# Differential attention output: sub-layer RMS norm computed token-major inside the PV bank, with the head norms taken out of the shared norm numbering

A Trainium2 kernel in raw Bass, reviewed for correctness before it was run.

## The reference

~~~python
import math
import jax, jax.numpy as jnp
from jax import lax
import numpy as np
D_MODEL = 1024
BATCH = 1
SEQ = 512
DEPTH = 2
N_MIXERS = 2
N_SSM_LAYERS = (DEPTH + 1) // 2
N_ATTN_LAYERS = DEPTH // 2
SSM_EXPAND = 2
D_INNER = SSM_EXPAND * D_MODEL
SSM_HEAD_DIM = 64
SSM_HEADS = D_INNER // SSM_HEAD_DIM
SSM_GROUPS = 8
SSM_STATE = 128
SSM_CONV = 4
SSM_CHUNK = 128
SSM_CONV_DIM = D_INNER + 2 * SSM_GROUPS * SSM_STATE
SSM_IN_DIM = 2 * D_INNER + 2 * SSM_GROUPS * SSM_STATE + SSM_HEADS
ATTN_HEAD_DIM = 64
ATTN_HEADS = D_MODEL // (2 * ATTN_HEAD_DIM)
ATTN_V_DIM = 2 * ATTN_HEAD_DIM
Q_BLOCK = 128
D_FF = 2816
FFN_CONV = 3
RMS_EPS = 1e-6
kernel_name = "hybrid_ssd_diffattn_convffn"
def rmsnorm(x, g):
    xf = x.astype(jnp.float32)
    y = xf * lax.rsqrt(jnp.mean(xf * xf, axis=-1, keepdims=True) + RMS_EPS)
    return (y * g.astype(jnp.float32)).astype(x.dtype)
def causal_dwconv(x, w, b):
    k_w = w.shape[0]
    s = x.shape[1]
    xp = jnp.pad(x, ((0, 0), (k_w - 1, 0), (0, 0)))
    y = xp[:, 0:s] * w[0]
    for k in range(1, k_w):
        y = y + xp[:, k:k + s] * w[k]
    return y + b
def ssd_chunked(xh, dA, Bm, Cm):
    b, s, h, p = xh.shape
    g, n = Bm.shape[2], Bm.shape[3]
    r = h // g
    l = SSM_CHUNK
    c = s // l
    x = xh.reshape(b, c, l, g, r, p)
    A = dA.reshape(b, c, l, g, r).transpose(0, 1, 3, 4, 2)
    Bc = Bm.reshape(b, c, l, g, n)
    Cc = Cm.reshape(b, c, l, g, n)
    A_cs = jnp.cumsum(A, axis=-1)
    causal = jnp.tril(jnp.ones((l, l), dtype=bool))
    seg = A_cs[..., :, None] - A_cs[..., None, :]
    L = jnp.exp(jnp.where(causal, seg, -jnp.inf))
    CB = jnp.einsum('bclgn,bcsgn->bcgls', Cc, Bc)
    y_diag = jnp.einsum('bcgls,bcgrls,bcsgrp->bclgrp', CB, L, x)
    decay = jnp.exp(A_cs[..., -1:] - A_cs)
    states = jnp.einsum('bcsgn,bcgrs,bcsgrp->bcgrpn', Bc, decay, x)
    chunk_decay = jnp.exp(A_cs[..., -1])
    def step(carry, inp):
        st, dec = inp
        return carry * dec[..., None, None] + st, carry
    init = jnp.zeros_like(states[:, 0])
    _, prev = lax.scan(step, init, (states.transpose(1, 0, 2, 3, 4, 5),
                                    chunk_decay.transpose(1, 0, 2, 3)))
    prev = prev.transpose(1, 0, 2, 3, 4, 5)
    y_off = jnp.einsum('bclgn,bcgrpn,bcgrl->bclgrp', Cc, prev, jnp.exp(A_cs))
    return (y_diag + y_off).reshape(b, s, h, p)
def mamba2_mixer(u, w_in, conv_w, conv_b, dt_bias, A_log, D_skip, norm_g, w_out):
    b, s, _ = u.shape
    f32 = jnp.float32
    proj = jnp.einsum('bsd,de->bse', u, w_in)
    z, xBC, dt = jnp.split(proj, [D_INNER, D_INNER + SSM_CONV_DIM], axis=-1)
    xBC = jax.nn.silu(causal_dwconv(xBC, conv_w, conv_b))
    xs, Bm, Cm = jnp.split(xBC, [D_INNER, D_INNER + SSM_GROUPS * SSM_STATE], axis=-1)
    xs = xs.reshape(b, s, SSM_HEADS, SSM_HEAD_DIM).astype(f32)
    Bm = Bm.reshape(b, s, SSM_GROUPS, SSM_STATE).astype(f32)
    Cm = Cm.reshape(b, s, SSM_GROUPS, SSM_STATE).astype(f32)
    dt = jax.nn.softplus(dt.astype(f32) + dt_bias.astype(f32))
    A = -jnp.exp(A_log.astype(f32))
    y = ssd_chunked(xs * dt[..., None], dt * A, Bm, Cm)
    y = y + xs * D_skip.astype(f32)[:, None]
    y = y.reshape(b, s, D_INNER) * jax.nn.silu(z.astype(f32))
    yg = y.reshape(b, s, SSM_GROUPS, D_INNER // SSM_GROUPS)
    yg = yg * lax.rsqrt(jnp.mean(yg * yg, axis=-1, keepdims=True) + RMS_EPS)
    y = yg.reshape(b, s, D_INNER) * norm_g.astype(f32)
    return jnp.einsum('bse,ed->bsd', y.astype(u.dtype), w_out)
def alibi_slopes(h):
    return jnp.exp2(-8.0 * jnp.arange(1, h + 1, dtype=jnp.float32) / h)
def diff_attention(u, w_qkv, lq1, lk1, lq2, lk2, subln_g, w_out, lambda_init):
    b, s, _ = u.shape
    f32 = jnp.float32
    H, dh = ATTN_HEADS, ATTN_HEAD_DIM
    qkv = jnp.einsum('bsd,de->bse', u, w_qkv)
    q, k, v = jnp.split(qkv, 3, axis=-1)
    q = q.reshape(b, s, H, 2, dh)
    k = k.reshape(b, s, H, 2, dh)
    v = v.reshape(b, s, H, ATTN_V_DIM)
    lam = (jnp.exp(jnp.sum(lq1.astype(f32) * lk1.astype(f32)))
           - jnp.exp(jnp.sum(lq2.astype(f32) * lk2.astype(f32))) + lambda_init)
    scale = dh ** -0.5
    slopes = alibi_slopes(H)
    kpos = jnp.arange(s)
    n_blk = s // Q_BLOCK
    def block(i):
        start = i * Q_BLOCK
        qb = lax.dynamic_slice_in_dim(q, start, Q_BLOCK, axis=1)
        sc = jnp.einsum('bqhtd,bkhtd->bhtqk', qb, k).astype(f32) * scale
        qpos = start + jnp.arange(Q_BLOCK)
        dist = (qpos[:, None] - kpos[None, :]).astype(f32)
        bias = -slopes[:, None, None, None] * dist
        sc = jnp.where(dist >= 0, sc + bias, -jnp.inf)
        pr = jax.nn.softmax(sc, axis=-1)
        a = pr[:, :, 0] - lam * pr[:, :, 1]
        return jnp.einsum('bhqk,bkhe->bqhe', a.astype(v.dtype), v)
    out = lax.map(block, jnp.arange(n_blk))
    out = out.transpose(1, 0, 2, 3, 4).reshape(b, s, H, ATTN_V_DIM)
    out = rmsnorm(out, subln_g) * (1.0 - lambda_init)
    return jnp.einsum('bse,ed->bsd', out.reshape(b, s, H * ATTN_V_DIM), w_out)
def conv_ffn(u, w_up, conv_w, conv_b, w_down):
    h = jnp.einsum('bsd,df->bsf', u, w_up)
    h = causal_dwconv(h, conv_w, conv_b)
    gate, up = jnp.split(h, 2, axis=-1)
    return jnp.einsum('bsf,fd->bsd', jax.nn.silu(gate) * up, w_down)
def setup_inputs(seed: int = 0) -> dict:
    key = jax.random.key(seed)
    ks = jax.random.split(key, 24)
    f32 = jnp.float32
    def nrm(k, shape, scale):
        return jax.random.normal(k, shape, f32) * scale
    NS, NA = N_SSM_LAYERS, N_ATTN_LAYERS
    dt0 = jnp.exp(jax.random.uniform(ks[4], (NS, SSM_HEADS), f32, math.log(1e-3), math.log(1e-1)))
    return {
        "x": nrm(ks[0], (BATCH, SEQ, D_MODEL), 1.0),
        "ssm_w_in": nrm(ks[1], (NS, D_MODEL, SSM_IN_DIM), D_MODEL ** -0.5),
        "ssm_conv_w": nrm(ks[2], (NS, SSM_CONV, SSM_CONV_DIM), SSM_CONV ** -0.5),
        "ssm_conv_b": nrm(ks[3], (NS, SSM_CONV_DIM), 0.02),
        "ssm_dt_bias": dt0 + jnp.log(-jnp.expm1(-dt0)),
        "ssm_A_log": jnp.log(jax.random.uniform(ks[5], (NS, SSM_HEADS), f32, 1.0, 16.0)),
        "ssm_D": 1.0 + nrm(ks[6], (NS, SSM_HEADS), 0.1),
        "ssm_norm_g": 1.0 + nrm(ks[7], (NS, D_INNER), 0.1),
        "ssm_w_out": nrm(ks[8], (NS, D_INNER, D_MODEL), D_INNER ** -0.5),
        "attn_w_qkv": nrm(ks[9], (NA, D_MODEL, 3 * D_MODEL), D_MODEL ** -0.5),
        "attn_lambda_q1": nrm(ks[10], (NA, ATTN_HEAD_DIM), 0.1),
        "attn_lambda_k1": nrm(ks[11], (NA, ATTN_HEAD_DIM), 0.1),
        "attn_lambda_q2": nrm(ks[12], (NA, ATTN_HEAD_DIM), 0.1),
        "attn_lambda_k2": nrm(ks[13], (NA, ATTN_HEAD_DIM), 0.1),
        "attn_subln_g": 1.0 + nrm(ks[14], (NA, ATTN_V_DIM), 0.1),
        "attn_w_out": nrm(ks[15], (NA, D_MODEL, D_MODEL), D_MODEL ** -0.5),
        "norm_mix_pre": 1.0 + nrm(ks[16], (DEPTH, D_MODEL), 0.1),
        "norm_mix_post": 1.0 + nrm(ks[17], (DEPTH, D_MODEL), 0.1),
        "norm_ffn_pre": 1.0 + nrm(ks[18], (DEPTH, D_MODEL), 0.1),
        "norm_ffn_post": 1.0 + nrm(ks[19], (DEPTH, D_MODEL), 0.1),
        "ffn_w_up": nrm(ks[20], (DEPTH, D_MODEL, 2 * D_FF), D_MODEL ** -0.5),
        "ffn_conv_w": nrm(ks[21], (DEPTH, FFN_CONV, 2 * D_FF), FFN_CONV ** -0.5),
        "ffn_conv_b": nrm(ks[22], (DEPTH, 2 * D_FF), 0.02),
        "ffn_w_down": nrm(ks[23], (DEPTH, D_FF, D_MODEL), D_FF ** -0.5),
    }
def reference(x, ssm_w_in, ssm_conv_w, ssm_conv_b, ssm_dt_bias, ssm_A_log, ssm_D, ssm_norm_g,
              ssm_w_out, attn_w_qkv, attn_lambda_q1, attn_lambda_k1, attn_lambda_q2,
              attn_lambda_k2, attn_subln_g, attn_w_out, norm_mix_pre, norm_mix_post,
              norm_ffn_pre, norm_ffn_post, ffn_w_up, ffn_conv_w, ffn_conv_b, ffn_w_down):
    for i in range(DEPTH):
        j = i // N_MIXERS
        hn = rmsnorm(x, norm_mix_pre[i])
        if i % N_MIXERS == 0:
            m = mamba2_mixer(hn, ssm_w_in[j], ssm_conv_w[j], ssm_conv_b[j], ssm_dt_bias[j],
                             ssm_A_log[j], ssm_D[j], ssm_norm_g[j], ssm_w_out[j])
        else:
            lambda_init = 0.8 - 0.6 * math.exp(-0.3 * i)
            m = diff_attention(hn, attn_w_qkv[j], attn_lambda_q1[j], attn_lambda_k1[j],
                               attn_lambda_q2[j], attn_lambda_k2[j], attn_subln_g[j],
                               attn_w_out[j], lambda_init)
        x = x + rmsnorm(m, norm_mix_post[i])
        hn = rmsnorm(x, norm_ffn_pre[i])
        f = conv_ffn(hn, ffn_w_up[i], ffn_conv_w[i], ffn_conv_b[i], ffn_w_down[i])
        x = x + rmsnorm(f, norm_ffn_post[i])
    return x
_drawn_inputs = setup_inputs
def setup_inputs(seed=0):
    import zlib
    import numpy as np
    out = dict(_drawn_inputs(seed))
    spreads = {}
    factors = {}
    for name, (base, spread) in spreads.items():
        noise = np.random.default_rng([zlib.crc32(name.encode()), seed]).standard_normal(out[name].shape)
        drawn = base * np.exp(spread * noise) if base else spread * noise
        out[name] = __import__('jax').numpy.asarray(drawn.astype(out[name].dtype))
    for name, factor in factors.items():
        out[name] = (out[name] * factor).astype(out[name].dtype)
    return out
~~~

## The kernel before

This version passed the check below.

Parts that the change does not touch are left out, as marked.

~~~python
import math
from contextlib import ExitStack, contextmanager
import numpy as np
import concourse.bass as bass
from concourse import mybir
F32 = mybir.dt.float32
F32R = mybir.dt.float32r
ALU = mybir.AluOpType
ACT = mybir.ActivationFunctionType
AX = mybir.AxisListType
P = 128
S = 512
NB = S // P
D = 1024
KC = D // P
DI = 2 * D
YC = DI // P
NG, HG, HD = 8, 4, 64
HS = NG * HG
SSM_T, FFN_T = 4, 3
NH, DH = 8, 64
DFF = 2816
FC = DFF // P
HU = FC // 2
UW = HU * P
EPS = 1e-6
QUAD = 32
LAMBDA_INIT = 0.8 - 0.6 * math.exp(-0.3 * 1)
MASKED = -1e30
NORM0 = 0
SSM0 = NORM0 + 8 * KC
SSMW = 4 * (SSM_T + 1) + 4
FFN0 = SSM0 + NG * SSMW
FFNW = 2 * (FFN_T + 1)
SUBLN = FFN0 + 2 * FC * FFNW
DTB = SUBLN + 1
ALOG = DTB + 1
NPAR = ALOG + 1
class Phase:
    def __init__(self, units, chunks, width, kind, prev):
        self.units, self.chunks, self.width, self.kind, self.prev = units, chunks, width, kind, prev
        self.U0 = prev.U0 + prev.units if prev else 0
# ... lines 43 to 57 left out
class Chain:
    def __init__(self, sem):
        self.sem, self.n, self.dyn = sem, 0, 0
    def __call__(self, ins):
        ins.then_inc(self.sem, 1)
        self.n += 1
    def value(self):
        return self.n + self.dyn
    @contextmanager
# ... lines 67 to 73 left out
def trunk(nc, x_in, w_mix, w_sout, w_up0, w_dn0, w_qkv, w_aout, w_up1, w_dn1, params, lam_in, out):
    ctx = ExitStack()
    with ctx:
        MIX, SOUT, UP0, DN0, QKV, AOUT, UP1, DN1 = PH = phases()
        dram_of = dict(zip(PH, (w_mix, w_sout, w_up0, w_dn0, w_qkv, w_aout, w_up1, w_dn1)))
        def sb(name, shape, dt=F32, scope=ctx):
            return scope.enter_context(nc.sbuf_tensor(name, shape, dt))
        def sem(name):
            return ctx.enter_context(nc.semaphore(name))
# ... lines 83 to 85 left out
        w_hi = sb("w_hi", [P, 2, UW], F32R)
        w_lo = sb("w_lo", [P, 2, UW], F32R)
        sb("lead_out", [P, 72])
        par = sb("par", [P, NPAR])
        lam_v = sb("lam_v", [P, 4 * DH])
        lam_p = sb("lam_p", [P, 2 * DH])
        lam_s = sb("lam_s", [P, 8])
        gsub = sb("gsub", [P, 1])
        slopes = sb("slopes", [P, NH])
        eps = sb("eps", [P, 1])
        ident = sb("ident", [P, P])
        ones = sb("ones", [P, P])
        mean_rows = sb("mean_rows", [P, 3, QUAD])
        root = sb("root", [P, NB])
        root_rows = sb("root_rows", [P, P])
        spare = sb("spare", [P, 1])
        rcol = sb("rcol", [P, NB])
        sb("lead_norm", [P, 952])
        r_pre = sb("r_pre", [P, S])
        ssq = sb("ssq", [P, S])
        sq = sb("sq", [P, 2, S])
        with ExitStack() as lap:
            first_raw = sb("first_raw", [P, 4, KC * P], scope=lap)
        hn_lo = sb("hn_lo", [P, KC, S], F32R)
        with ExitStack() as lap:
            mbuf = sb("mbuf", [P, KC, S], scope=lap)
        hn_hi = sb("hn_hi", [P, KC, S], F32R)
        with ExitStack() as lap:
            sq_all = sb("sq_all", [P, KC, S], scope=lap)
        with ExitStack() as ssm:
# ... lines 116 to 168 left out
        with ExitStack() as att:
            o_hi = sb("o_hi", [P, NH, S], F32R, scope=att)
            o_lo = sb("o_lo", [P, NH, S], F32R, scope=att)
            qT = sb("qT", [P, 2, S], scope=att)
            kT = sb("kT", [P, 2, S], scope=att)
            vT = sb("vT", [P, 2, S], scope=att)
            vtok = sb("vtok", [P, 2, NB, P], scope=att)
            dist_i = sb("dist_i", [P, S], mybir.dt.int32, scope=att)
            dist = sb("dist", [P, S], scope=att)
            sc = sb("sc", [P, 2, 2, S], scope=att)
            pr = sb("pr", [P, 2, 2, S], scope=att)
            at = sb("at", [P, NB, S], scope=att)
            aT = sb("aT", [P, NB, S], scope=att)
            ob = sb("ob", [P, S], scope=att)
            on = sb("on", [P, S], scope=att)
            with ExitStack() as lap:
                osq = sb("osq", [P, S], scope=lap)
                nmx = sb("nmx", [P, 2, 2], scope=lap)
                den = sb("den", [P, 2, 2], scope=lap)
                cf = sb("cf", [P, 2, 2], scope=lap)
            ay_hi, ay_lo = sb("ay_hi", [P, 2, KC * P], F32R, scope=att), sb("ay_lo", [P, 2, KC * P], F32R, scope=att)
            ax_hi, ax_lo = sb("ax_hi", [P, 2, KC * P], F32R, scope=att), sb("ax_lo", [P, 2, KC * P], F32R, scope=att)
        bank = [ctx.enter_context(nc.psum_tensor(f"bank{i}", [P, S], F32)) for i in range(2)]
        b_norm = ctx.enter_context(nc.psum_tensor("b_norm", [P, S], F32))
        b_x = ctx.enter_context(nc.psum_tensor("b_x", [P, 2, S], F32))
        b_cb = ctx.enter_context(nc.psum_tensor("b_cb", [P, S], F32))
        b_y = ctx.enter_context(nc.psum_tensor("b_y", [P, 2, S], F32))
        scores_in = (b_x, b_y)
        b_tr, b_pv = b_cb, b_norm
        scratch = nc.dram_tensor("scratch", [2, HS, S], F32).ap()
# ... lines 199 to 227 left out
            sem("btok_ready"), sem("skip_ready"), sem("col_ready"), sem("seg_ready"), sem("seg_exp"))
        xw_ready, cbm_ready, prev_ready, m_ready, cs_ready = (
            sem("xw_ready"), sem("cbm_ready"), sem("prev_ready"), sem("m_ready"), sem("cs_ready"))
        y_gated, ysq_ready, ysq_added, y_normed = (
            sem("y_gated"), sem("ysq_ready"), sem("ysq_added"), sem("y_normed"))
        yhi_ready, ylo_ready = sem("yhi_ready"), sem("ylo_ready")
        table_in = sem("table_in")
        gate_ready, hb_ready, hhi_ready, hlo_ready = (
            sem("gate_ready"), sem("hb_ready"), sem("hhi_ready"), sem("hlo_ready"))
        s_ready, s_taken, mx_ready, p_ready, a_ready, tr_ready, tr_copied = (
            sem("s_ready"), sem("s_taken"), sem("mx_ready"), sem("p_ready"),
            sem("a_ready"), sem("tr_ready"), sem("tr_copied"))
        pv_ready, ob_ready, on_ready, ohi_ready, olo_ready = (
            sem("pv_ready"), sem("ob_ready"), sem("on_ready"), sem("ohi_ready"), sem("olo_ready"))
        lam_dots, lam_exps, dist_made = sem("lam_dots"), sem("lam_exps"), sem("dist_made")
        ch = Chain(dve_done)
        N_CONST = 19
        MIX_CHAIN = 4 * (SSM_T - 1) + 6
        ATT_CHAIN = 2 * (4 * 3)
        order = ["pre0", "group"] + ["post1", "pre1", "post2", "pre2", "head"] + ["post3", "pre3", "post4"]
        norm_no, turn_no, n, k = {}, {}, 0, 0
        for name in order:
            norm_no[name], turn_no[name] = n, k
            n += {"group": NG, "head": NH}.get(name, 2 if name.startswith("post") else 1)
            k += {"group": NG, "head": NH}.get(name, 0 if name.startswith("post") else 1)
        squares0 = {"pre0": 0, **{f"post{b}": KC + (KC - 2) * (b - 1) for b in range(1, 5)}}
        added0 = {"pre0": 0, **{f"post{b}": KC - 1 + (KC - 2) * (b - 1) for b in range(1, 5)}}
        def gain(layer, kind, m):
            c = NORM0 + (layer * 4 + kind) * KC + m
            return par[:, c:c + 1]
        def col(c):
            return par[:, bass.ds(c, 1)]
        WIDE = (UP0, QKV, UP1)
        def slot_of(ph, j):
            return (ph.U0 + j) % 2
        def halves_of(ph, j, first=False):
            if first and ph in WIDE and j < 4:
# ... lines 265 to 299 left out
        def load_unit(sp, ph, j, rep):
# ... lines 301 to 310 left out
            elif not (isinstance(j, int) and ph.U0 + j < 2):
                sp.wait_ge(lo_made, ph.U0 + j - 1)
            sp.dma_start(raw[:, slot, 0:ph.width], dram_of[ph][j]).then_inc(raw_in[slot], 16)
        def made_at(ph, j):
            k = PH.index(ph) + 1
# ... lines 316 to 320 left out
        def split_hi(act, ph, j, rep):
# ... lines 322 to 325 left out
            if ph is AOUT and first and j in (2, 3):
                act.wait_ge(unit_done, QKV.U0 + 4)
            elif ph is AOUT and first and j in (4, 5):
                act.wait_ge(unit_done, U - 3)
# ... lines 330 to 339 left out
            nc.scalar.activation(halves_of(ph, j if own else rep, own or first and j < 4)[0], raw_of(ph, rep, first and j < 4),
                                 ACT.Copy).then_inc(hi_made, 1)
        def split_lo(pool, ph, j, rep):
            hi, lo = halves_of(ph, rep, ph is AOUT and isinstance(j, int))
            pool.wait_ge(hi_made, ph.U0 + j + 1)
            nc.gpsimd.tensor_tensor(lo, raw[:, slot_of(ph, rep), 0:ph.width], hi.bitcast(F32),
                                    ALU.subtract).then_inc(lo_made, 1)
        def split_lo_dve(dve, ph, j, rep=None):
            rep = j if rep is None else rep
# ... lines 349 to 351 left out
            nc.vector.tensor_tensor(lo, raw_of(ph, rep, first), hi.bitcast(F32),
                                    ALU.subtract).then_inc(lo_made, 1)
        def ahead(split, eng, ph, j, rep=None):
            if isinstance(j, int) and j >= ph.units:
# ... lines 356 to 371 left out
        def wait_up_bank(pe, ph, j):
            pv = ph.prev
            if isinstance(j, int) and j in (4, 5):
                pe.wait_ge(evac["out"], pv.before["out"] + pv.chunks - 5 + j)
            else:
                pe.wait_ge(evac["in"], ph.before["in"] + j - 3)
        def product(acc, slot, c, hi, lo, first, last, weights=None):
            wh, wl = weights or (w_hi[:, slot, :], w_lo[:, slot, :])
            wh, wl = wh[:, c * P:(c + 1) * P], wl[:, c * P:(c + 1) * P]
            nc.tensor.matmul(acc[:], wh, hi, start=first, stop=False)
            nc.tensor.matmul(acc[:], wh, lo, start=False, stop=False)
            return nc.tensor.matmul(acc[:], wl, hi, start=False, stop=last)
        def in_unit(pe, ph, j, rep, turn=None):
            pe.wait_ge(lo_made, ph.U0 + j + 1)
            if ph in (UP0, UP1):
                wait_up_bank(pe, ph, j)
                acc = up_acc(ph, rep)
            else:
                wait_bank(pe, ph, j)
                acc = acc_of(ph, rep)
            for c in range(KC):
                last = product(acc, slot_of(ph, rep), c, hn_hi[:, c, :], hn_lo[:, c, :],
                               c == 0, c == KC - 1)
                if turn is not None and c == 1:
                    root_turn(pe, turn)
            last.then_inc(unit_done, 1)
        def norm_stat(squares, mean):
            for b in range(NB):
                last = nc.tensor.matmul(b_norm[b * QUAD:(b + 1) * QUAD, 0:P], mean_rows[:, mean, :],
                                        squares[:, b * P:(b + 1) * P], start=True, stop=True)
            last.then_inc(stat_ready, 1)
        def norm_root(act, n):
            act.wait_ge(stat_ready, n + 1)
            nc.scalar.activation(root_rows[:], b_norm[:, 0:P], ACT.Sqrt, bias=eps[:]).then_inc(root_ready, 1)
        def root_turn(pe, n):
            pe.wait_ge(root_ready, n + 1)
            nc.tensor.transpose(b_norm[:, P:2 * P], root_rows[:], ident[:]).then_inc(root_turned, 1)
        def norm_col(dve, name, i=0):
            n = norm_no[name] + i
            dve.wait_ge(root_turned, turn_no[name] + i + 1)
            if not (isinstance(n, int) and n < 1):
                dve.wait_ge(rcol_ready, n)
                dve.wait_ge(bc_ready, n)
            nc.vector.reciprocal(rcol[:], b_norm[:, P:2 * P].rearrange("p (b q) -> p b q", q=QUAD)[:, :, 0]
                                 ).then_inc(rcol_ready, 1)
        def norm_bcast(pe, n):
            pe.wait_ge(rcol_ready, n + 1)
            for b in range(NB):
                last = nc.tensor.transpose(b_norm[:, b * P:(b + 1) * P], rcol[:, b:b + 1].to_broadcast([P, P]), ident[:])
            last.then_inc(bc_ready, 1)
        def square(act, name, m, rep, src):
            if isinstance(m, int) and m < 2:
                if name != "pre0":
                    act.wait_ge(stat_ready, norm_no[f"pre{int(name[4:]) - 1}"] + 1)
            else:
                act.wait_ge(sq_added, added0[name] + m - 1)
            return nc.scalar.activation(sq[:, rep % 2, :], src, ACT.Square)
        def add_square(pool, name, m, rep):
            if isinstance(m, int) and m == 0:
                if name != "pre0":
                    pool.wait_ge(stat_ready, norm_no[f"pre{int(name[4:]) - 1}"] + 1)
            else:
                pool.wait_ge(sq_added, added0[name] + m)
# ... lines 435 to 454 left out
        GAINS = {0: (None, (0, 0)), 1: ((0, 1), (0, 2)), 2: ((0, 3), (1, 0)), 3: ((1, 1), (1, 2)), 4: ((1, 3), None)}
        END = KC // 2 - 1
        PARTS_POOL = (0, 2, 4, 5, 6)
# ... lines 458 to 479 left out
        def part_bcast(pe, b, t):
            pe.wait_ge(rcol_ready, norm_no[f"post{b}"] + t + 1)
            for k in blocks(t):
                last = nc.tensor.transpose(part_norm(t)[:, k * P:(k + 1) * P],
                                           rcol[:, k:k + 1].to_broadcast([P, P]), ident[:])
            last.then_inc(bc_ready, 1)
        def pair_pe(pe, ph, b, hi, lo, tiles):
            k0 = 0
# ... lines 488 to 568 left out
        def boundary_act(act, b, nxt=None):
            if b == 0:
                for m in range(KC):
                    act.wait_ge(x_in_s[m], 16)
                    nc.scalar.activation(hn_hi[:, m, :], x[:, m, :], ACT.Copy,
                                         scale=gain(*GAINS[b][1], m)).then_inc(hnhi_ready, 1)
                    nc.scalar.activation(sq_all[:, m, :], x[:, m, :], ACT.Square).then_inc(sq_ready, 1)
                    if m == 1:
                        split_hi(act, nxt, 1, 1)
                split_hi(act, nxt, 2, 2)
                split_hi(act, nxt, 3, 3)
                norm_root(act, norm_no["pre0"])
                act.wait_ge(bc_ready, norm_no["pre0"] + 1)
                nc.scalar.activation(r_pre[:], b_norm[:], ACT.Copy).then_inc(rpre_copied, 1)
                split_hi(act, nxt, 4, 4)
                return
            ph = PH[2 * b - 1]
            def take(t, s):
                if t:
                    act.wait_ge(unit_done, ph.U0 + ph.units - 1 + s)
                else:
                    act.wait_ge(part_done, 2 * (b - 1) + s + 1)
                    act.wait_ge(sq_added, added0[f"post{b}"] + KC - 3 + s)
                nc.scalar.activation(sq[:, s, tokens(t)], part_acc(ph, t, s), ACT.Square).then_inc(part_squared, 1)
                ins = nc.scalar.activation(mbuf[:, 2 * END + s, tokens(t)], part_acc(ph, t, s), ACT.Copy)
                if t:
                    ins.then_inc(evac["out"], 1)
            def part_root(t):
                act.wait_ge(stat_ready, norm_no[f"post{b}"] + t + 1)
                cells = slice(blocks(t)[0], blocks(t)[-1] + 1)
                nc.scalar.activation(root[:, cells], part_norm(t)[:, cells], ACT.Sqrt,
                                     bias=eps[:]).then_inc(root_ready, 1)
            def chunk(t, m):
                act.wait_ge(x_new, x_no(b, t, m))
                nc.scalar.activation(hn_hi[:, m, tokens(t)], x[:, m, tokens(t)], ACT.Copy,
                                     scale=gain(*GAINS[b][1], m)).then_inc(hnhi_ready, 1)
                if m < 2:
                    act.wait_ge(stat_ready, norm_no[f"post{b}"] + t + 1)
                else:
                    act.wait_ge(pre_added, (KC - 1) * (2 * (b - 1) + t) + max(m - 2, 1))
                nc.scalar.activation(sq[:, m % 2, tokens(t)], x[:, m, tokens(t)], ACT.Square).then_inc(pre_squared, 1)
            take(0, 0)
            take(0, 1)
# ... lines 612 to 1126 left out
        def acs_dve(dve):
# ... lines 1128 to 1131 left out
            for c in range(NB):
                ins = nc.vector.tensor_tensor_scan(d_acs[:, c * P:(c + 1) * P], ones[0:HS, :],
                                                   d_e[:, c * P:(c + 1) * P], 0.0, ALU.mult, ALU.add)
            ins.then_inc(acs_ready, 1)
        def prev_dve(dve, g):
            dve.wait_ge(st_ready, g)
# ... lines 1138 to 1141 left out
            for c in range(1, NB - 1):
                dve.wait_ge(dve_done, ch.value())
                ch(nc.vector.tensor_tensor(
                    pdec[:], prev[:, c - 1, :, :],
                    ecs_bc[:, :, (c + 1) * P - 1:(c + 1) * P].to_broadcast([P, HG, HD]), ALU.mult))
                dve.wait_ge(dve_done, ch.value())
                ins = nc.vector.tensor_tensor(prev[:, c, :, :], pdec[:], st(c), ALU.add)
                if c < NB - 2:
                    ch(ins)
            ins.then_inc(prev_ready, 1)
        def decay_dve(dve, g):
            dve.wait_ge(seg_exp, g)
# ... lines 1154 to 1156 left out
        def mix_dve(dve, g, first=False, last=False):
# ... lines 1158 to 1171 left out
            if first:
# ... lines 1173 to 1179 left out
                nc.vector.tensor_copy(acs_g[:], acs_tok[:, :, 0:HG]).then_inc(col_ready, 1)
                dve.wait_ge(dve_done, ch.value())
            mix_conv(dve, g, 2, first)
            if first:
# ... lines 1184 to 1204 left out
            for wgt, dst in ((dt_tok, xdt), (wdec, xdd)):
                if first and wgt is wdec:
                    dve.wait_ge(dec_exp, 1)
                    ch(nc.vector.tensor_tensor(wdec[:], wdec[:], dt_tok[:], ALU.mult))
                    dve.wait_ge(dve_done, ch.value())
                for half in range(2):
                    ins = nc.vector.tensor_tensor(
# ... lines 1212 to 1214 left out
                        ALU.mult)
            ins.then_inc(xw_ready, 1)
            if first:
                split_lo_dve(dve, MIX, 8)
# ... lines 1219 to 1223 left out
            nc.vector.tensor_tensor(cbm[:].rearrange("p (c l) -> p c l", c=NB),
                                    b_cb[:].rearrange("p (c l) -> p c l", c=NB),
                                    tri[:].unsqueeze(1).to_broadcast([P, NB, P]), ALU.mult).then_inc(cbm_ready, 1)
            if first:
                split_lo_dve(dve, MIX, 9)
# ... lines 1229 to 1232 left out
        Y_ORDER = (4, 5, 6, 7, 0, 1, 2, 3) + tuple(range(YC // 2, YC))
        def y_split_act(act, ks):
            for k in ks:
                nc.scalar.activation(y_hi[:, k, :], y_at(k), ACT.Copy).then_inc(yhi_ready, 1)
        def y_split_dve(dve, ks):
            for k in ks:
                dve.wait_ge(yhi_ready, Y_ORDER.index(k) + 1)
                nc.vector.tensor_tensor(y_lo[:, k, :], y_at(k), y_hi[:, k, :].bitcast(F32),
                                        ALU.subtract).then_inc(ylo_ready, 1)
        def ffn_pe(pe, up, dn, layer):
            in_unit(pe, up, 4, 4)
# ... lines 1244 to 1253 left out
        def ffn_act(act, up, layer):
            def hidden_hi(m):
                act.wait_ge(hb_ready, layer * FC + m + 1)
                nc.scalar.activation(h_hi[:, m, :], hb[:], ACT.Copy).then_inc(hhi_ready, 1)
            def pair(m, rep, before=None, behind=None):
                if before is not None:
# ... lines 1260 to 1278 left out
        def ffn_dve(dve, up, layer):
            base = layer * FC
            def hidden_lo(m):
                dve.wait_ge(hhi_ready, base + m + 1)
                nc.vector.tensor_tensor(h_lo[:, m, :], hb[:], h_hi[:, m, :].bitcast(F32),
                                        ALU.subtract).then_inc(hlo_ready, 1)
            def pair(m, rep, gate=None, up_half=None, first=False):
                def lo(j, r):
# ... lines 1287 to 1305 left out
            ch(memzero)
            dve.wait_ge(dve_done, ch.value())
            pair(0, 0, 5, 6, True)
            pair(1, 2, None, 7, True)
# ... lines 1310 to 1319 left out
        def aout_step(pe, j, c):
            if c == 0:
# ... lines 1322 to 1324 left out
                else:
                    pe.wait_ge(s_taken, 4 * NH - 1)
            pe.wait_ge(olo_ready, c + 1)
            last = product(aout_acc(j), 0, c, o_hi[:, c, :], o_lo[:, c, :], c == 0, c == KC - 1,
                           halves_of(AOUT, j, True))
            if c == KC - 1:
                last.then_inc(unit_done, 1)
        def att_pe(pe, h, b):
# ... lines 1333 to 1345 left out
                for t in range(2):
                    last = nc.tensor.matmul(scores_in[i % 2][:, t, 0:keys],
                                            qT[DH * t:DH * t + DH, b1, i * P:(i + 1) * P],
                                            kT[DH * t:DH * t + DH, b1, 0:keys], start=True, stop=True)
                last.then_inc(s_ready, 1)
            def weights_back(i, name, a):
                bank_free(name)
                pe.wait_ge(a_ready, 4 * a + i + 1)
                for jb in range(i + 1):
                    last = nc.tensor.transpose(b_tr[:, jb * P:(jb + 1) * P], at[:, i, jb * P:(jb + 1) * P],
                                               ident[:])
                last.then_inc(tr_ready, 1)
            def fill(last_but_one=(), in_last=()):
                if not proj:
                    for j, c in in_last if late else last_but_one:
                        aout_step(pe, j, c)
            late = isinstance(h, int) and h == NH + 1
            started = isinstance(h, int) and h == 0
            starting = isinstance(h, int) and h == 1
            if proj and not (started or starting or isinstance(h, int) and h == 2):
                in_unit(pe, QKV, 3 * h, rep)
            if starting:
                in_unit(pe, QKV, 3 * h + 1, rep + 1)
            fill([(0, 0), (0, 1)], [(0, 5), (1, 5)])
            if two:
                weights_back(2, "t2", h - 2)
            if one:
                pe.wait_ge(evac["in"], QKV.before["in"] + 3 * h + (1 if starting else 0))
                scores(0)
                scores(1)
            fill([], [(2, 0), (2, 1)])
            if two:
                weights_back(3, "t3", h - 2)
            if proj and not (started or starting):
                in_unit(pe, QKV, 3 * h + 1, rep + 1)
            fill([(0, 2), (0, 3)], [(2, 2), (0, 6)])
            if one:
                bank_free("v")
                for c in range(NB):
                    last = nc.tensor.transpose(b_tr[:, c * P:(c + 1) * P], vT[:, b1, c * P:(c + 1) * P], ident[:])
                last.then_inc(tr_ready, 1)
            if two:
                pe.wait_ge(tr_copied, use(h, "t3") + 1)
                for jb in range(NB):
                    last = nc.tensor.matmul(b_pv[:, jb * P:S], vtok[:, b2, jb, :], aT[:, jb, jb * P:S],
                                            start=jb == 0, stop=jb == NB - 1)
                last.then_inc(pv_ready, 1)
            if one:
                scores(2)
                scores(3)
            fill([(1, 0), (1, 1)], [(1, 6), (2, 3)])
            if two:
                pe.wait_ge(ob_ready, h - 1)
                norm_stat(osq, 2)
            if proj and not started:
                in_unit(pe, QKV, 3 * h + 2, rep + 2, norm_no["head"] + h - 2 if two else None)
            if one:
                weights_back(0, "t0", h - 1)
            fill([(1, 2), (1, 3)], [(3, 0), (3, 1)])
            if two and not proj:
                root_turn(pe, norm_no["head"] + h - 2)
            fill([(0, 4), (1, 4)], [(3, 2), (2, 4)])
            if two:
                norm_bcast(pe, norm_no["head"] + h - 2)
            fill([], [(2, 5), (3, 3), (3, 4), (3, 5)])
            if starting:
                in_unit(pe, QKV, 3 * h + 3, rep + 3)
            if one:
                weights_back(1, "t1", h - 1)
        def att_act(act, h, b):
            proj = not (isinstance(h, int) and h >= NH)
            one = not (isinstance(h, int) and not 1 <= h <= NH)
            two = not (isinstance(h, int) and h < 2)
            rep = 3 * b
            b1 = 1 - b
            def probs(i):
# ... lines 1422 to 1425 left out
                for t in range(2):
                    ins = nc.scalar.activation(pr[:, sl, t, 0:keys], sc[:, sl, t, 0:keys], ACT.Exp,
                                               bias=nmx[:, sl, t:t + 1], accum_out=den[:, sl, t:t + 1])
                ins.then_inc(p_ready, 1)
            def copy_back(i, name, a):
                act.wait_ge(tr_ready, use(h, name) + 1)
                if name == "t0" and not (isinstance(a, int) and a == 0):
                    act.wait_ge(pv_ready, a)
                nc.scalar.activation(aT[:, 0:i + 1, i * P:(i + 1) * P],
                                     b_tr[:, 0:(i + 1) * P].rearrange("p (j q) -> p j q", j=i + 1),
                                     ACT.Copy).then_inc(tr_copied, 1)
            if two:
                copy_back(2, "t2", h - 2)
# ... lines 1439 to 1448 left out
                split_hi(act, AOUT, 3, 3)
            if proj and not (isinstance(h, int) and h == 0):
                ahead(split_hi, act, QKV, 3 * h + 3, rep + 3)
            if isinstance(h, int) and h == 0:
                act.wait_ge(lam_dots, 1)
                nc.scalar.activation(lam_s[:, 2:4], lam_s[:, 0:2], ACT.Exp).then_inc(lam_exps, 1)
            if one:
                act.wait_ge(tr_ready, use(h, "v") + 1)
                nc.scalar.activation(vtok[:, b1, :, :].rearrange("p c e -> p (c e)"), b_tr[:],
                                     ACT.Copy).then_inc(tr_copied, 1)
            if two:
                act.wait_ge(pv_ready, h - 1)
                nc.scalar.activation(ob[:], b_pv[:], ACT.Copy)
                nc.scalar.activation(osq[:], b_pv[:], ACT.Square).then_inc(ob_ready, 1)
                norm_root(act, norm_no["head"] + h - 2)
            if one:
                probs(2)
                probs(3)
                copy_back(0, "t0", h - 1)
            if proj and not (isinstance(h, int) and h == 0):
                ahead(split_hi, act, QKV, 3 * h + 4, rep + 4)
            if one:
                copy_back(1, "t1", h - 1)
            if two:
                act.wait_ge(on_ready, h - 1)
                nc.scalar.activation(o_hi[:, h - 2, :], on[:], ACT.Copy).then_inc(ohi_ready, 1)
        def att_dve(dve, h, b):
            proj = not (isinstance(h, int) and h >= NH)
            one = not (isinstance(h, int) and not 1 <= h <= NH)
            two = not (isinstance(h, int) and h < 2)
            rep = 3 * b
            def take(j, dst):
                u = 3 * h + j
                first = isinstance(u, int) and u < 4
                dve.wait_ge(unit_done, QKV.U0 + u + (3 if first and u < 2 else 1))
                acc = first_acc(QKV, u) if first else acc_of(QKV, rep + j)
                if dst is qT:
                    ins = nc.vector.scalar_tensor_tensor(dst[:, b, :], acc[:], DH ** -0.5,
                                                         r_pre[:], ALU.mult, ALU.mult)
                else:
                    ins = nc.vector.tensor_tensor(dst[:, b, :], acc[:], r_pre[:], ALU.mult)
                ins.then_inc(evac["in"], 1)
            def biased(i):
                n, keys, sl = 4 * (h - 1) + i, (i + 1) * P, i % 2
# ... lines 1493 to 1501 left out
            def combine(i):
# ... lines 1503 to 1508 left out
                ch(nc.vector.reciprocal(cf[:, sl, :], den[:, sl, :]))
                dve.wait_ge(dve_done, ch.value())
                ch(nc.vector.tensor_scalar(cf[:, sl, 1:2], cf[:, sl, 1:2], lam_s[:, 4:5], None, ALU.mult))
                ch(nc.vector.tensor_scalar(at[:, i, 0:keys], pr[:, sl, 0, 0:keys], cf[:, sl, 0:1], None, ALU.mult))
                dve.wait_ge(dve_done, ch.value())
                nc.vector.scalar_tensor_tensor(at[:, i, 0:keys], pr[:, sl, 1, 0:keys], cf[:, sl, 1:2],
                                               at[:, i, 0:keys], ALU.mult, ALU.add).then_inc(a_ready, 1)
            if proj:
                take(0, qT)
            if isinstance(h, int) and h == 1:
                dve.wait_ge(dist_made, 3)
                dve.wait_ge(lam_exps, 1)
                ch(nc.vector.tensor_tensor(lam_s[:, 4:5], lam_s[:, 3:4], lam_s[:, 2:3], ALU.subtract))
                dve.wait_ge(dve_done, ch.value())
                ch(nc.vector.tensor_scalar(lam_s[:, 4:5], lam_s[:, 4:5], -LAMBDA_INIT, None, ALU.add))
                dve.wait_ge(dve_done, ch.value())
            if one:
                biased(0)
                biased(1)
                combine(0)
                combine(1)
            if proj:
                take(1, kT)
            if one:
                biased(2)
                biased(3)
            if two:
                norm_col(dve, "head", h - 2)
            if one:
                combine(2)
            if proj:
                take(2, vT)
            if isinstance(h, int) and h == NH:
                split_lo_dve(dve, AOUT, 2)
            if two:
                dve.wait_ge(bc_ready, norm_no["head"] + h - 1)
                nc.vector.scalar_tensor_tensor(on[:], ob[:], gsub[:], b_norm[:], ALU.mult,
                                               ALU.mult).then_inc(on_ready, 1)
            if one:
                combine(3)
            if two:
                dve.wait_ge(ohi_ready, h - 1)
                nc.vector.tensor_tensor(o_lo[:, h - 2, :], on[:], o_hi[:, h - 2, :].bitcast(F32),
                                        ALU.subtract).then_inc(olo_ready, 1)
                dve.wait_ge(olo_ready, h - 1)
            if isinstance(h, int) and h == NH - 1:
                dve.wait_ge(lo_made, AOUT.U0 + 1)
                split_lo_dve(dve, AOUT, 1)
            if isinstance(h, int) and h == NH:
                split_lo_dve(dve, AOUT, 3)
        def att_rounds(eng, part, chained=None, plain=2, end=0):
            for h in range(plain):
                part(eng, h, h % 2)
            with eng.Fori(plain // 2, NH // 2 - end // 2) as i:
                if chained is None:
                    part(eng, 2 * i, 0)
# ... lines 1565 to 1575 left out
        def _(sp):
# ... lines 1577 to 1595 left out
            load_unit(sp, MIX, 9, 9)
            def group(g):
                for c in range(6):
                    if c == 5:
# ... lines 1600 to 1629 left out
        def _(pool):
            n = 0
            def const(ins):
                nonlocal n
                ins.then_inc(consts, 1)
                n += 1
            def picked(tile, base, step, cmp, fill, width=P):
                pool.wait_ge(consts, n)
                const(nc.gpsimd.affine_select(out=tile, in_=tile, compare_op=cmp, fill=fill, base=base,
                                              pattern=[[step, width]], channel_multiplier=1))
            const(nc.gpsimd.memset(ident[:], 0.0))
            picked(ident[:], 0, -1, ALU.not_equal, 1.0)
            const(nc.gpsimd.memset(ones[:], 1.0))
            const(nc.gpsimd.memset(eps[:], EPS))
            for i, width in enumerate((D, DI // NG, 2 * DH)):
                const(nc.gpsimd.memset(mean_rows[:, i, :], 1.0 / width))
            for h in range(NH):
                const(nc.gpsimd.memset(slopes[:, h:h + 1], 2.0 ** (-8.0 * (h + 1) / NH)))
            const(nc.gpsimd.memset(tri[:], 0.0))
            picked(tri[:], 0, -1, ALU.is_gt, 1.0)
            const(nc.gpsimd.memset(last_row[:], 0.0))
            picked(last_row[:], -(P - 1), 0, ALU.not_equal, 1.0)
            assert n == N_CONST, n
            boundary_pool(pool, 0, MIX)
            scale_c(pool, 0)
            add_y_squares(pool, NG)
            out_phase_pool(pool, SOUT, 1, UP0)
# ... lines 1657 to 1676 left out
        def _(act):
            act.wait_ge(consts, N_CONST)
            split_hi(act, MIX, 0, 0)
            act.wait_ge(par_in, 16)
# ... lines 1681 to 1709 left out
        def _(dve):
            dve.wait_ge(par_in, 16)
            dve.wait_ge(consts, N_CONST)
            ch(nc.vector.memset(ug_s[:, 0:SSM_T - 1], 0.0))
            split_lo_dve(dve, MIX, 0)
# ... lines 1715 to 1740 left out
            ch(nc.vector.tensor_tensor(lam_p[:], lam_v[:, 0:2 * DH], lam_v[:, 2 * DH:4 * DH], ALU.mult))
            dve.wait_ge(dve_done, ch.value())
            nc.vector.tensor_reduce(lam_s[:, 0:2], lam_p[:].rearrange("p (a d) -> p a d", a=2), AX.X,
                                    ALU.add).then_inc(lam_dots, 1)
# ... lines 1745 to 1751 left out
        def _(pe):
            pe.wait_ge(consts, N_CONST)
            boundary_pe(pe, 0, MIX)
            first_mix_pe(pe)
# ... lines 1756 to 1821 left out
def kernel(**inputs):
# ... lines 1823 to 1850 left out
    args = [nc.dram_tensor(k, v.shape, F32, kind="ExternalInput").ap() for k, v in arrays.items()]
    out = nc.dram_tensor("out", (P, KC, S), F32, kind="ExternalOutput").ap()
# ... lines 1853 to 1856 left out
~~~

## The change

The change takes the per-head RMS norm of the attention output off the shared norm machinery of mean matmul, root turn and broadcast. The PV product is formed token-major, so each token's sum of squares comes from ScalarE's `accum_out` on a `Square`. A [P, NB] root and reciprocal then scale the rows. PE turns the normalised head back to feature-major in the same PSUM bank, where the sub-norm gain becomes a per-partition scale applied while the result is split into `o_hi` and `o_lo`. This drops `ob` and one row of `mean_rows`.

~~~diff
--- before.py
+++ after.py
@@ -94,14 +94,14 @@
         slopes = sb("slopes", [P, NH])
         eps = sb("eps", [P, 1])
         ident = sb("ident", [P, P])
         ones = sb("ones", [P, P])
-        mean_rows = sb("mean_rows", [P, 3, QUAD])
+        mean_rows = sb("mean_rows", [P, 2, QUAD])
         root = sb("root", [P, NB])
         root_rows = sb("root_rows", [P, P])
         spare = sb("spare", [P, 1])
         rcol = sb("rcol", [P, NB])
-        sb("lead_norm", [P, 952])
+        sb("lead_norm", [P, 984])
         r_pre = sb("r_pre", [P, S])
         ssq = sb("ssq", [P, S])
         sq = sb("sq", [P, 2, S])
         with ExitStack() as lap:
@@ -178,12 +178,13 @@
             sc = sb("sc", [P, 2, 2, S], scope=att)
             pr = sb("pr", [P, 2, 2, S], scope=att)
             at = sb("at", [P, NB, S], scope=att)
             aT = sb("aT", [P, NB, S], scope=att)
-            ob = sb("ob", [P, S], scope=att)
-            on = sb("on", [P, S], scope=att)
+            sb("gap_o", [P, S], scope=att)
+            on = sb("on", [P, NB, P], scope=att)
             with ExitStack() as lap:
-                osq = sb("osq", [P, S], scope=lap)
+                osq = sb("osq", [P, NB, P], scope=lap)
+                osum, oroot, ocol = (sb(n, [P, NB], scope=lap) for n in ("osum", "oroot", "ocol"))
                 nmx = sb("nmx", [P, 2, 2], scope=lap)
                 den = sb("den", [P, 2, 2], scope=lap)
                 cf = sb("cf", [P, 2, 2], scope=lap)
             ay_hi, ay_lo = sb("ay_hi", [P, 2, KC * P], F32R, scope=att), sb("ay_lo", [P, 2, KC * P], F32R, scope=att)
@@ -236,21 +237,22 @@
             sem("gate_ready"), sem("hb_ready"), sem("hhi_ready"), sem("hlo_ready"))
         s_ready, s_taken, mx_ready, p_ready, a_ready, tr_ready, tr_copied = (
             sem("s_ready"), sem("s_taken"), sem("mx_ready"), sem("p_ready"),
             sem("a_ready"), sem("tr_ready"), sem("tr_copied"))
-        pv_ready, ob_ready, on_ready, ohi_ready, olo_ready = (
-            sem("pv_ready"), sem("ob_ready"), sem("on_ready"), sem("ohi_ready"), sem("olo_ready"))
+        pv_ready, osum_ready, oroot_ready, on_ready, on_turned, ohi_ready, olo_ready = (
+            sem("pv_ready"), sem("osum_ready"), sem("oroot_ready"), sem("on_ready"), sem("on_turned"),
+            sem("ohi_ready"), sem("olo_ready"))
         lam_dots, lam_exps, dist_made = sem("lam_dots"), sem("lam_exps"), sem("dist_made")
         ch = Chain(dve_done)
-        N_CONST = 19
+        N_CONST = 18
         MIX_CHAIN = 4 * (SSM_T - 1) + 6
-        ATT_CHAIN = 2 * (4 * 3)
-        order = ["pre0", "group"] + ["post1", "pre1", "post2", "pre2", "head"] + ["post3", "pre3", "post4"]
+        ATT_CHAIN = 2 * (4 * 3 + 1)
+        order = ["pre0", "group"] + ["post1", "pre1", "post2", "pre2"] + ["post3", "pre3", "post4"]
         norm_no, turn_no, n, k = {}, {}, 0, 0
         for name in order:
             norm_no[name], turn_no[name] = n, k
-            n += {"group": NG, "head": NH}.get(name, 2 if name.startswith("post") else 1)
-            k += {"group": NG, "head": NH}.get(name, 0 if name.startswith("post") else 1)
+            n += {"group": NG}.get(name, 2 if name.startswith("post") else 1)
+            k += {"group": NG}.get(name, 0 if name.startswith("post") else 1)
         squares0 = {"pre0": 0, **{f"post{b}": KC + (KC - 2) * (b - 1) for b in range(1, 5)}}
         added0 = {"pre0": 0, **{f"post{b}": KC - 1 + (KC - 2) * (b - 1) for b in range(1, 5)}}
         def gain(layer, kind, m):
             c = NORM0 + (layer * 4 + kind) * KC + m
@@ -380,9 +382,9 @@
             wh, wl = wh[:, c * P:(c + 1) * P], wl[:, c * P:(c + 1) * P]
             nc.tensor.matmul(acc[:], wh, hi, start=first, stop=False)
             nc.tensor.matmul(acc[:], wh, lo, start=False, stop=False)
             return nc.tensor.matmul(acc[:], wl, hi, start=False, stop=last)
-        def in_unit(pe, ph, j, rep, turn=None):
+        def in_unit(pe, ph, j, rep):
             pe.wait_ge(lo_made, ph.U0 + j + 1)
             if ph in (UP0, UP1):
                 wait_up_bank(pe, ph, j)
                 acc = up_acc(ph, rep)
@@ -391,10 +393,8 @@
                 acc = acc_of(ph, rep)
             for c in range(KC):
                 last = product(acc, slot_of(ph, rep), c, hn_hi[:, c, :], hn_lo[:, c, :],
                                c == 0, c == KC - 1)
-                if turn is not None and c == 1:
-                    root_turn(pe, turn)
             last.then_inc(unit_done, 1)
         def norm_stat(squares, mean):
             for b in range(NB):
                 last = nc.tensor.matmul(b_norm[b * QUAD:(b + 1) * QUAD, 0:P], mean_rows[:, mean, :],
@@ -1354,8 +1354,13 @@
                 for jb in range(i + 1):
                     last = nc.tensor.transpose(b_tr[:, jb * P:(jb + 1) * P], at[:, i, jb * P:(jb + 1) * P],
                                                ident[:])
                 last.then_inc(tr_ready, 1)
+            def turn_output(n):
+                pe.wait_ge(on_ready, n)
+                for i in range(NB):
+                    last = nc.tensor.transpose(b_pv[:, i * P:(i + 1) * P], on[:, i, :], ident[:])
+                last.then_inc(on_turned, 1)
             def fill(last_but_one=(), in_last=()):
                 if not proj:
                     for j, c in in_last if late else last_but_one:
                         aout_step(pe, j, c)
@@ -1385,29 +1390,27 @@
                     last = nc.tensor.transpose(b_tr[:, c * P:(c + 1) * P], vT[:, b1, c * P:(c + 1) * P], ident[:])
                 last.then_inc(tr_ready, 1)
             if two:
                 pe.wait_ge(tr_copied, use(h, "t3") + 1)
-                for jb in range(NB):
-                    last = nc.tensor.matmul(b_pv[:, jb * P:S], vtok[:, b2, jb, :], aT[:, jb, jb * P:S],
-                                            start=jb == 0, stop=jb == NB - 1)
+                if not (isinstance(h, int) and h == 2):
+                    pe.wait_ge(olo_ready, h - 2)
+                for i in range(NB):
+                    for jb in range(i + 1):
+                        last = nc.tensor.matmul(b_pv[:, i * P:(i + 1) * P], aT[:, jb, i * P:(i + 1) * P],
+                                                vtok[:, b2, jb, :], start=jb == 0, stop=jb == i)
                 last.then_inc(pv_ready, 1)
             if one:
                 scores(2)
                 scores(3)
             fill([(1, 0), (1, 1)], [(1, 6), (2, 3)])
-            if two:
-                pe.wait_ge(ob_ready, h - 1)
-                norm_stat(osq, 2)
             if proj and not started:
-                in_unit(pe, QKV, 3 * h + 2, rep + 2, norm_no["head"] + h - 2 if two else None)
+                in_unit(pe, QKV, 3 * h + 2, rep + 2)
             if one:
                 weights_back(0, "t0", h - 1)
             fill([(1, 2), (1, 3)], [(3, 0), (3, 1)])
-            if two and not proj:
-                root_turn(pe, norm_no["head"] + h - 2)
             fill([(0, 4), (1, 4)], [(3, 2), (2, 4)])
             if two:
-                norm_bcast(pe, norm_no["head"] + h - 2)
+                turn_output(h - 1)
             fill([], [(2, 5), (3, 3), (3, 4), (3, 5)])
             if starting:
                 in_unit(pe, QKV, 3 * h + 3, rep + 3)
             if one:
@@ -1457,11 +1460,15 @@
                 nc.scalar.activation(vtok[:, b1, :, :].rearrange("p c e -> p (c e)"), b_tr[:],
                                      ACT.Copy).then_inc(tr_copied, 1)
             if two:
                 act.wait_ge(pv_ready, h - 1)
-                nc.scalar.activation(ob[:], b_pv[:], ACT.Copy)
-                nc.scalar.activation(osq[:], b_pv[:], ACT.Square).then_inc(ob_ready, 1)
-                norm_root(act, norm_no["head"] + h - 2)
+                for i in range(NB):
+                    ins = nc.scalar.activation(osq[:, i, :], b_pv[:, i * P:(i + 1) * P], ACT.Square,
+                                               accum_out=osum[:, i:i + 1])
+                ins.then_inc(osum_ready, 1)
+                act.wait_ge(osum_ready, h - 1)
+                nc.scalar.activation(oroot[:], osum[:], ACT.Sqrt, bias=eps[:],
+                                     scale=1.0 / (2 * DH)).then_inc(oroot_ready, 1)
             if one:
                 probs(2)
                 probs(3)
                 copy_back(0, "t0", h - 1)
@@ -1469,10 +1476,10 @@
                 ahead(split_hi, act, QKV, 3 * h + 4, rep + 4)
             if one:
                 copy_back(1, "t1", h - 1)
             if two:
-                act.wait_ge(on_ready, h - 1)
-                nc.scalar.activation(o_hi[:, h - 2, :], on[:], ACT.Copy).then_inc(ohi_ready, 1)
+                act.wait_ge(on_turned, h - 1)
+                nc.scalar.activation(o_hi[:, h - 2, :], b_pv[:], ACT.Copy, scale=gsub[:]).then_inc(ohi_ready, 1)
         def att_dve(dve, h, b):
             proj = not (isinstance(h, int) and h >= NH)
             one = not (isinstance(h, int) and not 1 <= h <= NH)
             two = not (isinstance(h, int) and h < 2)
@@ -1532,25 +1539,25 @@
             if one:
                 biased(2)
                 biased(3)
             if two:
-                norm_col(dve, "head", h - 2)
+                dve.wait_ge(oroot_ready, h - 1)
+                ch(nc.vector.reciprocal(ocol[:], oroot[:]))
+                dve.wait_ge(dve_done, ch.value())
+                nc.vector.tensor_tensor(on[:], b_pv[:].rearrange("p (i e) -> p i e", i=NB),
+                                        ocol[:].unsqueeze(2).to_broadcast([P, NB, P]), ALU.mult).then_inc(on_ready, 1)
             if one:
                 combine(2)
             if proj:
                 take(2, vT)
             if isinstance(h, int) and h == NH:
                 split_lo_dve(dve, AOUT, 2)
-            if two:
-                dve.wait_ge(bc_ready, norm_no["head"] + h - 1)
-                nc.vector.scalar_tensor_tensor(on[:], ob[:], gsub[:], b_norm[:], ALU.mult,
-                                               ALU.mult).then_inc(on_ready, 1)
             if one:
                 combine(3)
             if two:
                 dve.wait_ge(ohi_ready, h - 1)
-                nc.vector.tensor_tensor(o_lo[:, h - 2, :], on[:], o_hi[:, h - 2, :].bitcast(F32),
-                                        ALU.subtract).then_inc(olo_ready, 1)
+                nc.vector.scalar_tensor_tensor(o_lo[:, h - 2, :], b_pv[:], gsub[:], o_hi[:, h - 2, :].bitcast(F32),
+                                               ALU.mult, ALU.subtract).then_inc(olo_ready, 1)
                 dve.wait_ge(olo_ready, h - 1)
             if isinstance(h, int) and h == NH - 1:
                 dve.wait_ge(lo_made, AOUT.U0 + 1)
                 split_lo_dve(dve, AOUT, 1)
@@ -1640,9 +1647,9 @@
             const(nc.gpsimd.memset(ident[:], 0.0))
             picked(ident[:], 0, -1, ALU.not_equal, 1.0)
             const(nc.gpsimd.memset(ones[:], 1.0))
             const(nc.gpsimd.memset(eps[:], EPS))
-            for i, width in enumerate((D, DI // NG, 2 * DH)):
+            for i, width in enumerate((D, DI // NG)):
                 const(nc.gpsimd.memset(mean_rows[:, i, :], 1.0 / width))
             for h in range(NH):
                 const(nc.gpsimd.memset(slopes[:, h:h + 1], 2.0 ** (-8.0 * (h + 1) / NH)))
             const(nc.gpsimd.memset(tri[:], 0.0))
~~~

## The check

The check is the build for the chip, then a run in the instruction-level simulator with its race detector on. The run must end, and the outputs must be finite and agree with the reference within bounds. The ways it can end:

A. it passes
B. a data race: two accesses to the same memory (SBUF, PSUM or DRAM) that nothing orders, a PSUM bank conflict among them
C. a semaphore race: a wait that different increments can meet, or an increment or clear that is not ordered with a wait and can change what the wait sees
D. deadlock or hang: instructions wait on each other for ever, whether the build finds the cycle, the simulator stops, or the run times out
E. NaN or inf turns up in an output or on the way
F. wrong values: finite, but they differ from the reference by more than the check allows
G. a read of memory that was never written or still holds another tile's data, or an access out of bounds
H. the build refuses the kernel: no space, an operand or instruction that the hardware rules do not allow, or a check of the builder such as low-precision accumulation
I. the chip stops the program with an error

## The review, before the run

**PSUM bank `b_pv` (= `b_norm`), the most shared object.** Per round it goes PE, ACT, DVE, PE, ACT, DVE:
- PV matmuls end in `pv_ready`.
- ACT squares end in `osum_ready`, and the root in `oroot_ready`.
- DVE reads the bank for `on` and raises `on_ready`.
- PE `turn_output` overwrites the bank and raises `on_turned`.
- ACT writes `o_hi` and raises `ohi_ready`.
- DVE reads the bank again for `o_lo` and raises `olo_ready`.

The next PV waits `pe.wait_ge(olo_ready, h - 2)`. Round h-1 raises `olo_ready` to exactly h-2, so the loop closes. No two engines touch the bank together. Round 2 skips the wait, and its first write stands where the old one did. Post3 reuses the bank only after AOUT steps with c = 7, which wait for `olo_ready` 8.

**Accumulation.** The groups for i = 0..3 are sequential in one bank, with `start=jb==0, stop=jb==i`. The Trainium skill's PSUM page says a starting matmul clears written bits, not data, so finished column blocks survive. No group is open when another starts.

**Layout.** `aT[:, jb, q]` as stationary and `vtok[:, b2, jb, :]` as moving give [q, e]. Only jb ≤ i is read, which is what `copy_back(i)` writes. The transpose returns [e, q], so `gsub` is again per partition. The mean is 1/(2*DH) = 1/128, as needed.

**Deadlock.** The new edge makes PV(h) wait for the end of DVE round h-1. That needs ACT's `o_hi` at the end of round h-1, after `copy_back(1)`, and PE's `weights_back(1)` of round h-1. None needs PE round h. Inside a round, `on` needs `biased(2)` and `biased(3)`, whose scores precede `turn_output` on PE. In round 9 the fills before `turn_output(8)` need at most `olo_ready` 7, supplied by round 8.

**Reuse in flight.**
- `on`: DVE rewrites it after `ohi_ready`, which follows `on_turned`.
- `oroot`, `osum`, `ocol`: the next writes follow the next `pv_ready` or `oroot_ready`, hence the previous `olo_ready`.
- `at[:, 2]` and `at[:, 3]`: DVE formerly passed `root_turned` before `combine(2)`. Now `oroot_ready` implies `pv_ready`, which follows `weights_back(2)` and `weights_back(3)` in PE order.
- `at[:, 0]` and `at[:, 1]`: `ohi_ready` comes after `copy_back(1)`, so they stay covered.

**Counts.** N_CONST is 1+1+1+1+2+8+2+2 = 18. `combine` chains 3 for each of four blocks, and the reciprocal adds one, so 13 per round and 26 per trip; both `one` and `two` hold in the loop. Removing "head" takes its eight out of both norm and turn numbering, with the matching stat, root, turn, column and broadcast increments.

**Space.** `mean_rows` loses 32 floats and `lead_norm` gains 32. `gap_o` keeps `on` in place. The lap grows from 524 to 536 floats, still inside the first 1024-float slot of `ay_hi`. The new columns are first written in round 2, after the early QKV units are done. In the visible last-round schedule, `unit_done` for AOUT follows `olo_ready` 8.

**Operands.** `accum_out` overwrites, as `den` already relies on. `activation` with an AP `scale` and F32R output is used for `hn_hi`. Each DVE instruction has one PSUM tensor input, within the limit on the skill's PSUM page. `o_lo` subtracts from the same product that ACT rounded. ACT's new `gsub` read is ordered through DVE, the earlier reader, via `on_ready` and `on_turned`.

**Least trusted.** The omitted lines deserve the least trust: a caller still passing `turn` to `in_unit`, a leftover `norm_no["head"]` or `ob_ready`, or an overlay in the `ay_*` region. Any leftover name would stop the build. Nothing shown suggests one.

A 0.87, B 0.03, C 0.01, D 0.03, E 0.01, F 0.02, G 0.01, H 0.02, I 0.00

Forecast: A

## The result

The version passed the check. It also gave the right result on a Trainium2 chip.

## Why

The bank `b_pv`, which is also `b_norm`, carries the largest risk. It is now live from the PV matmuls until DVE has made `o_lo`, with three engines taking turns.

- **PE to ACT:** `act.wait_ge(pv_ready, h - 1)` precedes the four `Square` passes.
- **ACT to DVE:** `dve.wait_ge(oroot_ready, h - 1)` precedes DVE's read for `on`.
- **DVE to PE:** `pe.wait_ge(on_ready, n)` precedes the transposes that overwrite the bank.
- **PE to ACT and on to DVE:** `on_turned` gates `o_hi`, and `ohi_ready` gates `o_lo`.
- **Back to PE:** `pe.wait_ge(olo_ready, h - 2)` gates the next PV. Round h-1 is the one that raises `olo_ready` to h-2.

That last wait is new because the last read moved to a later DVE instruction. Before, DVE's last read of `b_norm` was the `on` product. ACT then waited for `on_ready` at the end of the round, and its later copies let PE go on. Now DVE reads the bank after ACT's `o_hi`, so ACT's progress no longer covers it. In rounds 3 to 8 no other line shown orders `o_lo` before the next PV. In round 9 the fill `(0, 6)` ahead of PV already waits for `olo_ready` 7. Without the wait, a data race on the bank in the earlier rounds would be expected (not run).

The new edge closes no cycle. On DVE, `o_lo` of round h-1 stands before anything of round h. It needs `ohi_ready` from the end of ACT's round h-1. That needs `turn_output` and `weights_back(1)` from PE's round h-1, which stand before PE's PV of round h.

In round 9, the fills before `turn_output(8)` reach c = 6 at most. They need `olo_ready` 7, which round 8 supplies.

Accumulation is sound because each column block finishes before the next starts, with `start=jb == 0, stop=jb == i`. The Trainium skill's PSUM page states that a starting matmul clears written bits over the bank but leaves data alone. Had the loops been nested with `jb` outside and a start for each block, a later start would have cleared an open block's bits and its partial sum would have been overwritten (not run).

The small statistics are guarded too. ACT waits `act.wait_ge(osum_ready, h - 1)` before its own `Sqrt` reads `osum`, and DVE waits on `dve_done` before `ocol` is used. The Trainium skill's VectorE page reports that same-engine reads of a value just written can come back stale on a chip without a semaphore.

The counts moved with the code:

- `N_CONST` is 18, after one `mean_rows` memset left.
- `ATT_CHAIN` is 2 * 13 = 26, for twelve `combine` steps and one reciprocal per round. Left at 24, it would be two short per trip (not run; the lines that use `ATT_CHAIN` are left out).
- "head" left `order` together with its statistics, turns and broadcasts. Kept there, the numbers of post3 and later norms would be eight too high, and their waits would ask for increments that nobody makes (not run).

The layout is right as well. `aT` as stationary gives tokens on partitions, so `osum` is per token. The transpose puts features back on partitions, so `gsub` again serves as a per-partition scale. The divisor 2 * DH = 128 replaces the dropped mean row.

The evidence does not settle by reading how the other users of the `ay_hi` space are ordered against `osum`, `oroot` and `ocol`. The lines for `halves_of` and most of `split_hi` are left out. There, the clean run with the race detector is the evidence, and no run leaves a single wait out.

## On a chip

The result reports a right answer on a Trainium2 chip, so correctness there does not hang on the simulator alone. The check's race detector covers unordered accesses to a PSUM bank, which the skill's PSUM page says can raise an error and return wrong data on a chip. Whether the table-based `Sqrt` is accurate enough is something the ScalarE page advises measuring.

## The review in hindsight

The forecast was right. The deciding step was following the bank past `o_hi` to its new last reader and counting the wait: "Round h-1 raises `olo_ready` to exactly h-2, so the loop closes." It then checked the same edge for a cycle with the round-9 fills, and the counts 18 and 26 hold.

One real gap remains. The review names `osum_ready` as the end of the squares but never tests ACT's own read of `osum` after its accumulator write. The line that closes it is `act.wait_ge(osum_ready, h - 1)`, and the matching one on DVE is the `dve_done` wait before `ocol` is read.

## What to carry to other kernels

When a change moves the last read of a reused PSUM bank to another engine or later in the round, find the wait that lets the next writer in and check that it now follows the new reader, with the trip number worked out. When steps leave a shared numbering, recount every constant and chain length that included them. Check too that a value which an engine produces through an accumulator and reads again itself has a semaphore wait in between: the skill's VectorE page reports a ScalarE accumulator output read stale as the next instruction's `scale`.
